# A change to a kernel

A Trainium2 kernel in raw Bass. Each change is traced through the code before it is run; then its result is given, and at the end why.

## The inputs

From the reference program:

~~~python
D_MODEL = 1024
BATCH = 1
SEQ = 1024
DEPTH = 2
CHUNK = 64
Q_BLOCK = 128
ROPE_THETA = 10000.0
NORM_EPS = 1e-6
SUBLN_EPS = 1e-5
N_A_LAYERS = DEPTH // 2
N_B_LAYERS = DEPTH - N_A_LAYERS
MLA_HEADS = D_MODEL // 128
MLA_NOPE = 128
MLA_ROPE = 64
MLA_V = 128
MLA_Q_LORA = 3 * D_MODEL // 8
MLA_KV_LORA = D_MODEL // 4
DIFF_HEADS = D_MODEL // 128
DIFF_HEAD_DIM = 64
DIFF_V_DIM = 2 * DIFF_HEAD_DIM
D_FF = 11 * D_MODEL // 4
CONV_WIDTH = 3
kernel_name = "yoco_mla_diffattn_convffn_trunk"
_drawn_inputs = setup_inputs
def setup_inputs(seed: int = 0) -> dict:
    key = jax.random.key(seed)
    ks = iter(jax.random.split(key, 32))
    def w(shape, fan_in):
        return jax.random.normal(next(ks), shape, jnp.float32) * fan_in ** -0.5
    def gain(shape):
        return 1.0 + 0.02 * jax.random.normal(next(ks), shape, jnp.float32)
    d_lat = MLA_Q_LORA + MLA_KV_LORA + MLA_ROPE
    x = jax.random.normal(next(ks), (BATCH, SEQ, D_MODEL), jnp.float32)
    return {
        "x": x,
        "g_attn_pre": gain((DEPTH, D_MODEL)),
        "g_attn_post": gain((DEPTH, D_MODEL)),
        "g_ffn_pre": gain((DEPTH, D_MODEL)),
        "g_ffn_post": gain((DEPTH, D_MODEL)),
        "mla_w_down": w((N_A_LAYERS, D_MODEL, d_lat), D_MODEL),
        "mla_g_q_lat": gain((N_A_LAYERS, MLA_Q_LORA)),
        "mla_w_uq": w((N_A_LAYERS, MLA_Q_LORA, MLA_HEADS * (MLA_NOPE + MLA_ROPE)), MLA_Q_LORA),
        "mla_g_kv_lat": gain((N_A_LAYERS, MLA_KV_LORA)),
        "mla_w_ukv": w((N_A_LAYERS, MLA_KV_LORA, MLA_HEADS * (MLA_NOPE + MLA_V)), MLA_KV_LORA),
        "mla_w_o": w((N_A_LAYERS, MLA_HEADS * MLA_V, D_MODEL), MLA_HEADS * MLA_V),
        "shared_g_kv": gain((D_MODEL,)),
        "shared_w_kv": w((D_MODEL, DIFF_HEADS * (2 * DIFF_HEAD_DIM + DIFF_V_DIM)), D_MODEL),
        "diff_w_q": w((N_B_LAYERS, D_MODEL, DIFF_HEADS * 2 * DIFF_HEAD_DIM), D_MODEL),
        "diff_lambda": 0.1 * jax.random.normal(next(ks), (N_B_LAYERS, 4, DIFF_HEAD_DIM), jnp.float32),
        "diff_g_subln": gain((N_B_LAYERS, DIFF_V_DIM)),
        "diff_w_o": w((N_B_LAYERS, DIFF_HEADS * DIFF_V_DIM, D_MODEL), DIFF_HEADS * DIFF_V_DIM),
        "ffn_w_up": w((DEPTH, D_MODEL, 2 * D_FF), D_MODEL),
        "ffn_conv_w": w((DEPTH, CONV_WIDTH, 2 * D_FF), CONV_WIDTH),
        "ffn_conv_b": 0.01 * jax.random.normal(next(ks), (DEPTH, 2 * D_FF), jnp.float32),
        "ffn_w_down": w((DEPTH, D_FF, D_MODEL), D_FF),
    }
def setup_inputs(seed=0):
    import zlib
    import numpy as np
    out = dict(_drawn_inputs(seed))
    spreads = {}
    factors = {'g_ffn_post': 3.647,
     'mla_g_q_lat': 2.969,
     'shared_g_kv': 15.326,
     'diff_g_subln': 40.328,
     'ffn_conv_b': 4.783}
    for name, (base, spread) in spreads.items():
        noise = np.random.default_rng([zlib.crc32(name.encode()), seed]).standard_normal(out[name].shape)
        drawn = base * np.exp(spread * noise) if base else spread * noise
        out[name] = __import__('jax').numpy.asarray(drawn.astype(out[name].dtype))
    for name, factor in factors.items():
        out[name] = (out[name] * factor).astype(out[name].dtype)
    return out
~~~

## The kernel

This version passes the check below. Parts that the changes do not touch are left out, as marked.

~~~python
import math
from contextlib import ExitStack
import concourse.bass as bass
from concourse import mybir
F32 = mybir.dt.float32
F32R = mybir.dt.float32r
BF16 = mybir.dt.bfloat16
ALU = mybir.AluOpType
ACT = mybir.ActivationFunctionType
AX = mybir.AxisListType
P = 128
T = 1024
D = 1024
KT = D // P
HB = 512
HEADS = D // 128
PAIRS = HEADS // 2
DFF = 11 * D // 4
HT = DFF // P
QT = 3 * D // 8 // P
KVT = D // 4 // P
LT = QT + KVT + 1
GROUPS = HT // 2
NJ = T // 256
# ... lines 25 to 43 left out
_at = 0
for _name, _n in [("attn_pre0", KT), ("attn_post0", KT), ("ffn_pre0", KT), ("ffn_post0", KT),
                  ("attn_pre1", KT), ("attn_post1", KT), ("ffn_pre1", KT), ("ffn_post1", KT),
                  ("kv", KT), ("q_lat", QT), ("kv_lat", KVT), ("subln", 1)]:
# ... lines 48 to 125 stand in the diff
            count[sort] = count.get(sort, 0) + 1
        if s[0] == "C" and s[2] != "V" and s[3] == 1 and rotated(s):
            count["W"] = count.get("W", 0) + 1
    return out, count
def rotated(s):
    return s[-1] is not None and s[0] == "C" and (s[2] == "E" or ROT["kind"] == "diff")
ROT = {"kind": "mla"}
class Body:
    def __init__(self, kind, order):
        ROT["kind"] = kind
        self.steps, self.n = numbered(order)
        self.release = {}
        for s, c in self.steps:
            if s[0] == "C":
                for u in s[4]:
                    self.release[u] = c.get("C", 0) + 1
    def get(self, k):
# ... lines 143 to 150 stand in the diff
def total(bs, k):
    return bs[0].get(k) + (PAIRS - 1) * bs[1].get(k) + bs[2].get(k)
def trunk(nc, xT, W, small, conv, lam_in, cos_in, sin_in, consts, outT):
    ctx = ExitStack()
    with ctx:
# ... lines 156 to 182 left out
        m["mla"] = dict(
            K=[at("mk0", 12, 2, F32R), at("mk1", 36, 2, F32R)],
            Q=[at("mq0", 14, 2, F32R), at("mq1", 38, 2, F32R)],
            E=at("mqe", 40, 2, F32R), V=at("mv", 22, 4, F32R, [P, 2, KT, 256]),
            PT=at("mpt", 34, 2, F32R), prob=at("mprob", 42, 4), prob1=None,
            raw=at("mraw", 46, 1), t1=at("mt1", 47, 1), sw=at("msw", 48, 1),
            cos=at("mcos", 49, 1), sin=at("msin", 50, 1), ost=at("most", 26, 2, F32R))
        m["diff"] = dict(
            K=[at("dk0", 28, 2, F32R), at("dk1", 30, 2, F32R)],
            Q=[at("dq0", 32, 2, F32R), at("dq1", 34, 2, F32R)],
            V=at("dv", 22, 4, F32R, [P, 2, KT, 256]),
            PT=at("dpt", 26, 2, F32R), prob=at("dprob", 36, 4), prob1=at("dprob1", 40, 2),
# ... lines 195 to 219 left out
        def bank(b, n=1):
            return ps[:, b * HB:(b + n) * HB]
        o_dram = nc.dram_tensor("o_dram", (HEADS, P, 2048), F32, kind="Internal").ap()
        x_dram = nc.dram_tensor("x_dram", (P, KT * T), F32, kind="Internal").ap()
        def sem(name):
            return ctx.enter_context(nc.semaphore(name))
        w_loaded = [sem("w_loaded0"), sem("w_loaded1")]
        w_gained = sem("w_gained")
        w_hi_done, w_split = sem("w_hi_done"), sem("w_split")
        consts_in, mask_in, table_in, par_in, conv_in, x_in, x_spilled, x_out, lam_loaded = (sem(n) for n in (
            "consts_in", "mask_in", "table_in", "par_in", "conv_in", "x_in", "x_spilled", "x_out", "lam_loaded"))
        consts_ready, lam_step, lam_exp = sem("consts_ready"), sem("lam_step"), sem("lam_exp")
        mask_ready, eps_set, lam_mul_done, lam_diff = (sem(n) for n in (
            "mask_ready", "eps_set", "lam_mul_done", "lam_diff"))
        proj_done, proj_out = sem("proj_done"), sem("proj_out")
        a_sq, ss_add, a_stat, a_ln, a_rstd = (sem(n) for n in ("a_sq", "ss_add", "a_stat", "a_ln", "a_rstd"))
        a_normed, x_new, x_sq, x_stat, x_ln, x_rstd = (sem(n) for n in (
            "a_normed", "x_new", "x_sq", "x_stat", "x_ln", "x_rstd"))
        h_f, h_hi, h_lo = sem("h_f"), sem("h_hi"), sem("h_lo")
        l_sq, l_stat, l_ln, l_rstd, l_norm, l_hi, l_lo, l_swap, l_rot1, l_rot2 = (sem(n) for n in (
            "l_sq", "l_stat", "l_ln", "l_rstd", "l_norm", "l_hi", "l_lo", "l_swap", "l_rot1", "l_rot2"))
        sc_done, sc_max, sc_exp, m_rec, m_one, m_done = (sem(n) for n in (
            "sc_done", "sc_max", "sc_exp", "m_rec", "m_one", "m_done"))
        t_done, t_hi, t_lo, pv_done, o_copied, o_sq, o_ln, o_rstd, o_hi, o_lo = (sem(n) for n in (
# ... lines 244 to 250 stand in the diff
        block = ctx.enter_context(nc.Block())
        CH = {"lat": 0}
        CH["mla"] = 2 * LT
        CH["wo0"] = CH["mla"] + total(MLA_B, "C")
# ... lines 255 to 261 stand in the diff
        ASQ0 = {"wo0": 0, "ffn0": 2 * KT, "wo1": 3 * KT, "ffn1": 5 * KT}
        def slot_of(kind, name, parity):
            if kind == "mla":
                return {"E": 1}.get(name, 1 - parity)
            return {"K": 0, "Q": 1}[name]
        def unit_of(kind, prologue, s):
            name, parity = s[2], s[1]
            if kind == "mla":
                if prologue:
                    return 1 if name == "E" else 0
                return {"V": 0, "E": 3}.get(name, 1 + parity)
            if prologue:
                return 0 if name == "K" else 1
            return {"V": 0, "K": 2 + 2 * parity, "Q": 3 + 2 * parity}[name]
        def counts(kind, body, i):
            pro, mid, _ = KINDS[kind]
# ... lines 278 to 286 stand in the diff
        def gain(name, k):
            c = SMALL[name] + k
            return par[:, c:c + 1]
        def half_of(t, k, half):
            return t[:, k, half * HB:(half + 1) * HB]
        def products(pe, out, pairs, done):
            n = len(pairs)
            for i, (wh, wl, xh, xl) in enumerate(pairs):
                pe.matmul(out, wh, xh, start=i == 0, stop=False)
                pe.matmul(out, wh, xl, start=False, stop=False)
                last = pe.matmul(out, wl, xh, start=False, stop=i == n - 1)
            last.then_inc(done, 1)
# ... lines 299 to 301 left out
        def _(sp):
# ... lines 303 to 314 left out
        def _(pool):
# ... lines 316 to 333 left out
            def norm_help(n, first=False, tails=True):
# ... lines 335 to 340 left out
                def tail(i, half, k):
                    pool.wait_ge(h_hi, n * 16 + i + 1)
                    pool.tensor_tensor(half_of(h, 2 * k + 1, half), hf[:, 0, (i % 2) * HB:(i % 2 + 1) * HB],
                                       half_of(h, 2 * k, half).bitcast(F32), ALU.subtract).then_inc(h_lo, 1)
# ... lines 345 to 357 left out
            def attention(kind, before, norm=None):
                u0, ch = UNIT0[kind], CH[kind]
                pro, mid, end = KINDS[kind]
# ... lines 361 to 378 left out
                def body(i, b, n_units, skip):
                    cb = c1 + i * mid.get("C")
                    for u in range(skip, n_units):
                        if u >= 2:
                            free = (proj_done, cb + b.release[u - 2])
                        else:
                            free = (proj_done, cb - mid.get("C") + mid.release[nu - 2 + u])
# ... lines 386 to 394 left out
            def out_product(name, before):
                u0, ch = UNIT0[name], CH[name]
                for u in range(2):
                    split(u, u0 + u, before[u])
                with pool.Fori(1, KT // 2) as q:
                    free = pairs_free(ch, q - 1)
# ... lines 401 to 403 left out
            def ffn(layer, before):
# ... lines 405 to 430 left out
            with pool.Fori(1, LT // 2) as q:
                free = pairs_free(0, q - 1)
                for u in range(2):
                    split(u, 2 * q + u, free[u])
            before = attention("mla", pairs_free(0, LT // 2 - 1))
            before = out_product("wo0", before)
            before = ffn(0, before)
            pool.wait_ge(par_in, 16)
            before = attention("diff", before, norm=2)
            before = out_product("wo1", before)
            before = ffn(1, before)
            norm_help(4, tails=False)
        @block.tensor
        def _(pe):
# ... lines 445 to 456 left out
            def pair_of_units(unit, ch, first_bank_use, norm):
                for half in range(2):
                    for u in range(2):
                        if half == 0:
                            pe.wait_ge(w_split, unit + u + 1)
                        if not first_bank_use:
                            pe.wait_ge(proj_out, ch + 2 * half + u - 3)
                        todo = []
                        for k in range(KT):
                            if norm is not None:
                                wait_h(norm, half, k)
# ... lines 468 to 473 left out
                            last = pe.matmul(out, wl, xh, start=False, stop=final)
                        last.then_inc(proj_done, 1)
            def latents():
# ... lines 477 to 479 left out
                for t in range(QT + KVT):
                    for half in range(2):
                        pe.wait_ge(l_sq, t + 1)
                        pe.matmul(bank((4 if t < QT else 6) + half), ones[:, :], half_of(lat_sq, t % 2, half),
                                  start=t in (0, QT), stop=t in (QT - 1, QT + KVT - 1)).then_inc(l_stat, 1)
            def attention(kind):
                b = m[kind]
                pro, mid, end = KINDS[kind]
# ... lines 488 to 494 stand in the diff
                            o = out[:, tt * 256:(tt + 1) * 256]
                            prs = []
                            if mla:
# ... lines 498 to 508 left out
                            for i, (wh, wl, xh, xl) in enumerate(prs):
                                pe.matmul(o, wh, xh, start=i == 0, stop=False)
                                pe.matmul(o, wh, xl, start=False, stop=False)
                                last = pe.matmul(o, wl, xh, start=False, stop=i == n - 1)
                        last.then_inc(proj_done, 1)
# ... lines 514 to 516 left out
                    if mla:
                        src, k0, kn = {"K": (ckv, QT, KVT), "Q": (cq, 0, QT), "E": (cq, 0, QT)}[name]
                    else:
                        src, k0, kn = h, 0, KT
                    prs = []
                    for k in range(kn):
                        if prologue and not mla:
                            wait_h(2, part, k)
                        wh, wl = blk(slot, k0 + k)
                        prs.append((wh, wl, half_of(src, 2 * k, part), half_of(src, 2 * k + 1, part)))
                    products(pe, out, prs, proj_done)
                def steps(body, i):
                    n0 = counts(kind, body, i)
                    ch = CH[kind] - att0(kind, "C") + n0["C"]
# ... lines 531 to 537 stand in the diff
                            _, parity, j, q, comp = s
                            L = 256 * (j + 1)
                            first = j == 0 and q == 0 and comp == 0
                            t = cc["S"]
# ... lines 542 to 548 stand in the diff
                            for lo in range(0, L, HB):
                                hi_ = min(L, lo + HB)
                                kc = slice(lo, hi_)
                                out = ps[:, 2 * (t % 2) * HB + lo:2 * (t % 2) * HB + hi_]
                                Q, K = b["Q"][parity], b["K"][parity]
                                if mla:
                                    terms = [(Q[:, 0, qc], K[:, 0, kc]), (Q[:, 0, qc], K[:, 1, kc]),
                                             (Q[:, 1, qc], K[:, 0, kc])]
                                    E = b["E"]
# ... lines 558 to 566 left out
                                order = terms + rope
                                for n, (lh, rh) in enumerate(order):
                                    last = pe.matmul(out, lh, rh, start=n == 0, stop=n == len(order) - 1)
                                    if n == 0 and masked:
                                        mo = ps[:, 2 * (t % 2) * HB + L - 256:2 * (t % 2) * HB + L]
                                        pe.matmul(mo, mask_q[mrows, q * P:(q + 1) * P], mask_k[mrows, :],
                                                  start=False, stop=False)
# ... lines 574 to 584 stand in the diff
                        elif s[0] == "P":
                            _, parity, j, g = s
                            if j == 0 and parity == 0:
                                pe.wait_ge(proj_out, ch + 4)
                            pe.wait_ge(t_lo, n0["P"] + cc["P"] + 1)
                            if g == 0 and (j, parity) != (0, 0):
                                pe.wait_ge(o_lo if mla else o_copied, 2 * NJ * i + NJ * parity + j)
                            r = cc["P"] % 2
                            V = b["V"]
                            vc = slice(parity * P, (parity + 1) * P)
                            out = bank(7)[:, 0:256]
                            for e in range(2):
                                k = 2 * g + e
                                pc = slice(r * HB + e * 256, r * HB + (e + 1) * 256)
                                ph, pl = b["PT"][:, 0, pc], b["PT"][:, 1, pc]
                                pe.matmul(out, V[:, 0, k, vc], ph, start=k == 0, stop=False)
                                pe.matmul(out, V[:, 0, k, vc], pl, start=False, stop=False)
                                last = pe.matmul(out, V[:, 1, k, vc], ph, start=False, stop=k == 2 * j + 1)
# ... lines 603 to 609 stand in the diff
                steps(pro, 0)
                with pe.Fori(0, PAIRS - 1) as i:
                    steps(mid, i)
                steps(end, PAIRS - 1)
# ... lines 614 to 619 stand in the diff
                with pe.Fori(1, KT // 2) as q:
                    pair_of_units(UNIT0[name] + 2 * q, CH[name] + 4 * q, False, None)
            def ffn(layer):
                u0, up0, dn0 = UNIT0[f"ffn{layer}"], 4 * HT * layer, 8 * GROUPS * layer
                c0, h0 = 2 * HT * layer, HT * layer
                def up(n, unit, slots, wait):
                    for half in range(2):
                        for u in range(2):
# ... lines 628 to 631 left out
                            for k in range(KT):
                                wait_h(2 * layer + 1, half, k)
# ... lines 634 to 638 left out
                                last = pe.matmul(out, wl, xh, start=False, stop=k == KT - 1)
                            last.then_inc(up_done, 1)
                def down(g, par_, part, unit, slot):
                    pe.wait_ge(w_split, unit + 1)
                    pe.wait_ge(hid_lo, h0 + 2 * g + 2)
                    for f4 in range(4):
# ... lines 645 to 647 left out
                        for half in range(2):
                            out = bank(4 + 2 * (f % 2) + half)
                            for k in range(2):
# ... lines 651 to 655 left out
                                last = pe.matmul(out, wl, xh, start=False, stop=k == 1)
# ... lines 657 to 697 left out
        def _(act):
# ... lines 699 to 702 left out
            def x_norm(n, first=False, heads=True):
# ... lines 704 to 712 left out
                def head(i, half, k):
# ... lines 714 to 732 left out
            def latents():
# ... lines 734 to 745 left out
                for t in range(QT + KVT):
                    act.wait_ge(l_norm, t + 1)
                    dst = cq[:, 2 * t, :] if t < QT else ckv[:, 2 * (t - QT), :]
                    act.activation(dst, lat[:, t, :], ACT.Copy).then_inc(l_hi, 1)
                act.wait_ge(l_rot2, 1)
                act.activation(kpe[:, 0, :], lat[:, LT - 1, :], ACT.Copy).then_inc(l_hi, 1)
# ... lines 752 to 755 left out
            def attention(kind):
                b = m[kind]
                pro, mid, end = KINDS[kind]
                mla = kind == "mla"
                nth = 0 if mla else 1
                def steps(body, i, first=0, stop=None):
                    n0 = counts(kind, body, i)
                    ch = CH[kind] - att0(kind, "C") + n0["C"]
                    o0 = 2 * NJ * PAIRS * nth
# ... lines 765 to 771 stand in the diff
                            nxt = 1 - parity
                            act.wait_ge(proj_done, n + 1)
                            if name == "V":
                                act.activation(b["V"][:, 0, 2 * part:2 * part + 2, :],
                                               src.rearrange("p (t n) -> p t n", t=2), ACT.Copy).then_inc(c_act, 1)
                            elif name == "E" or not mla:
                                if part == 0:
                                    act.wait_ge(swap_in, 64 * (n0["W"] + cc["W"]))
                                act.activation(half_of(b["raw"], 0, part), src, ACT.Copy).then_inc(c_act, 1)
                                if part == 1:
                                    act.wait_ge(c_act, n0["A"] + cc["A"] + 1)
                                    act.wait_ge(r_lo, n0["R"] + cc["R"])
                                    swap(b["sw"], b["raw"], 0, swap_in)
                            else:
                                act.activation(half_of(b[name][nxt], 0, part), src, ACT.Copy,
                                               scale=MLA_SCALE if name == "Q" else 1.0).then_inc(c_act, 1)
                        elif s[0] == "R":
                            name = s[2]
                            act.wait_ge(r_sum, n0["R"] + cc["R"] + 1)
                            if name == "E":
                                act.wait_ge(sc_done, n0["S"] + cc["S"])
# ... lines 793 to 795 left out
                            act.activation(dst[:, 0, :], b["t1"][:, 0, :], ACT.Copy, scale=scale).then_inc(r_hi, 1)
                        elif s[0] == "S":
                            _, parity, j, q, comp = s
                            t, L = cc["S"], 256 * (j + 1)
                            act.wait_ge(sc_max, n0["S"] + t + 1)
                            e = (2 * j + q) % 4
                            dst = b["prob"][:, e, 0:L] if comp == 0 else b["prob1"][:, q, 0:L]
                            act.activation(dst, ps[:, 2 * (t % 2) * HB:2 * (t % 2) * HB + L], ACT.Exp,
                                           bias=nb[:, t % 8:t % 8 + 1],
                                           accum_out=sums[:, 2 * e + comp:2 * e + comp + 1]).then_inc(sc_exp, 1)
# ... lines 806 to 812 stand in the diff
                                act.wait_ge(pv_done, n0["P"] + cc["P"] + 1)
                                if mla:
                                    store_head(body, i, parity, j, bank(7)[:, 0:256], o0)
                                else:
                                    act.activation(b["o32"][:, 0, (j % 2) * 256:(j % 2) * 256 + 256],
                                                   bank(7)[:, 0:256], ACT.Copy).then_inc(o_copied, 1)
                                    act.wait_ge(o_copied, 2 * NJ * i + NJ * parity + j + 1)
# ... lines 820 to 822 left out
                        elif s[0] == "N":
# ... lines 824 to 827 left out
                            act.wait_ge(proj_out, n + 1)
                            store_head(body, i, parity, j, b["o32"][:, 0, (j % 2) * 256:(j % 2) * 256 + 256], o0)
                def store_head(body, i, parity, j, src, o0):
                    hh = 2 * i + parity
                    cols = slice(j * 256, (j + 1) * 256)
                    if body is end and (mla or parity == 1):
# ... lines 834 to 854 stand in the diff
            def out_squares(layer):
                ch, c0 = CH[f"wo{layer}"], SQ0[f"wo{layer}"]
                def pair(q):
                    for n in range(4):
                        half, u = n // 2, n % 2
                        act.wait_ge(proj_out, ch + 4 * q + n + 1)
# ... lines 861 to 868 left out
            def ffn(layer):
                up0, c0, h0 = 4 * HT * layer, 2 * HT * layer, HT * layer
                def tile(n, tp, hp, k):
# ... lines 872 to 880 left out
                    act.activation(hid[:, 4 * hp + 2 * k, :], tg[:, 2 * tp, :], ACT.Copy).then_inc(hid_hi, 1)
                act.wait_ge(conv_in, 16 * (layer + 1))
                tile(0, 0, 0, 0)
                tile(1, 1, 0, 1)
                with act.Fori(0, (GROUPS - 1) // 2) as mm:
# ... lines 886 to 892 stand in the diff
                        act.wait_ge(ss_add, s0 + f - 1)
                    act.activation(sq[:, f % 2, :], a[:, f, :], ACT.Square).then_inc(a_sq, 1)
            act.dma_start(x[:, :, :].rearrange("p k n -> p (k n)"), xT).then_inc(x_in, 16)
            act.dma_start(par[:, :], small).then_inc(par_in, 16)
            act.dma_start(ident[:, :], consts[:, 0:128]).then_inc(consts_in, 16)
            act.dma_start(cst[:, 0, 0:512], consts[:, 128:640]).then_inc(mask_in, 16)
            act.dma_start(lam_raw[:, :], lam_in).then_inc(lam_loaded, 16)
            act.dma_start(cv[:, :], conv[0, :, :]).then_inc(conv_in, 16)
            b = m["mla"]
            act.dma_start(b["cos"][:, 0, :], cos_in).then_inc(table_in, 16)
# ... lines 903 to 908 stand in the diff
            latents()
            attention("mla")
            act.wait_ge(pv_done, total(MLA_B, "P"))
            act.wait_ge(o_lo, 2 * NJ * PAIRS)
# ... lines 913 to 927 left out
            act.wait_ge(o_lo, 2 * 2 * NJ * PAIRS)
# ... lines 929 to 935 left out
        def _(dve):
# ... lines 937 to 998 left out
            def attention(kind):
                b = m[kind]
                pro, mid, end = KINDS[kind]
                mla = kind == "mla"
                nth = 0 if mla else 1
                o0 = 2 * NJ * PAIRS * nth
                dve.wait_ge(table_in, 32 * (nth + 1))
                def tail(dst, src, hi, done, scale=1.0):
                    if scale == 1.0:
                        dve.tensor_tensor(dst, src, hi.bitcast(F32), ALU.subtract).then_inc(done, 1)
                    else:
                        dve.scalar_tensor_tensor(dst, src, scale, hi.bitcast(F32), ALU.mult, ALU.subtract
                                                 ).then_inc(done, 1)
                def store_tail(body, i, parity, j, src):
                    hh = 2 * i + parity
                    cols = slice(j * 256, (j + 1) * 256)
                    dve.wait_ge(o_hi, o0 + NJ * hh + j + 1)
                    dst = h[:, 2 * hh:2 * hh + 2, cols] if body is end and (mla or parity == 1) else b["ost"][:, :, cols]
                    tail(dst[:, 1, :], src, dst[:, 0, :], o_lo)
                def steps(body, i):
                    n0 = counts(kind, body, i)
                    ch = CH[kind] - att0(kind, "C") + n0["C"]
# ... lines 1021 to 1027 stand in the diff
                            dve.wait_ge(c_act, n0["A"] + cc["A"] + 1)
                            if name == "V":
                                v = b["V"][:, :, 2 * part:2 * part + 2, :]
                                dve.tensor_tensor(v[:, 1], src.rearrange("p (t n) -> p t n", t=2),
                                                  v[:, 0].bitcast(F32), ALU.subtract).then_inc(proj_out, 1)
                            elif name == "E" or not mla:
                                dve.wait_ge(r_lo, n0["R"] + cc["R"])
                                dve.tensor_tensor(half_of(b["t1"], 0, part), src, half_of(b["cos"], 0, part),
                                                  ALU.mult).then_inc(proj_out, 1)
# ... lines 1037 to 1040 left out
                        elif s[0] == "R":
                            name = s[2]
                            r = n0["R"] + cc["R"]
                            dve.wait_ge(swap_in, 64 * (n0["W"] + cc["W"]))
# ... lines 1045 to 1055 left out
                        elif s[0] == "S":
                            _, parity, j, q, comp = s
                            t, L = cc["S"], 256 * (j + 1)
                            dve.wait_ge(sc_done, n0["S"] + t + 1)
                            dve.tensor_reduce(nb[:, t % 8:t % 8 + 1], ps[:, 2 * (t % 2) * HB:2 * (t % 2) * HB + L],
                                              AX.X, ALU.max, negate=True).then_inc(sc_max, 1)
# ... lines 1062 to 1069 stand in the diff
                            if mla:
                                dve.tensor_scalar(b["prob"][:, e, 0:L], b["prob"][:, e, 0:L], rec[:, 2 * e:2 * e + 1], None,
                                                  ALU.mult).then_inc(m_done, 1)
                            else:
                                dve.tensor_scalar(b["prob1"][:, q, 0:L], b["prob1"][:, q, 0:L], rec[:, 2 * e + 1:2 * e + 2],
                                                  lamb[:, 0:1], ALU.mult, ALU.mult).then_inc(m_one, 1)
                                dve.wait_ge(m_one, mm - att0("diff", "M") + 1)
                                dve.scalar_tensor_tensor(b["prob"][:, e, 0:L], b["prob"][:, e, 0:L], rec[:, 2 * e:2 * e + 1],
                                                         b["prob1"][:, q, 0:L], ALU.mult, ALU.add
                                                         ).then_inc(m_done, 1)
                        elif s[0] == "T":
# ... lines 1081 to 1087 stand in the diff
                                store_tail(body, i, parity, j, bank(7)[:, 0:256])
                        elif s[0] == "N":
                            j = s[2]
                            dve.wait_ge(o_rstd, n0["N"] + cc["N"] + 1)
                            o = b["o32"][:, 0, (j % 2) * 256:(j % 2) * 256 + 256]
                            r = b["osq"][:, 0, 512 + (j % 2) * 256:512 + (j % 2) * 256 + 256]
                            dve.scalar_tensor_tensor(o, o, lamb[:, 1:2], r, ALU.mult, ALU.mult
                                                     ).then_inc(proj_out, 1)
# ... lines 1096 to 1100 left out
            def out_product(layer):
                ch, c0, q0 = CH[f"wo{layer}"], SQ0[f"wo{layer}"], ASQ0[f"wo{layer}"]
                dve.wait_ge(o_lo, 2 * NJ * PAIRS * (layer + 1))
                dve.memset(ss[:, :, :], 0.0).then_inc(ss_add, 1)
                dve.wait_ge(ss_add, c0)
                with dve.Fori(0, KT // 2) as q:
                    for n in range(4):
                        half, u = n // 2, n % 2
                        dve.wait_ge(proj_done, ch + 4 * q + n + 1)
                        dve.tensor_copy(a[:, bass.ds(2 * q + u, 1), half * HB:(half + 1) * HB]
                                        .rearrange("p a n -> p (a n)"), bank(2 * half + u)).then_inc(proj_out, 1)
# ... lines 1112 to 1115 left out
            def ffn(layer):
                c0, h0, d0 = 2 * HT * layer, HT * layer, 8 * GROUPS * layer
# ... lines 1118 to 1159 left out
                s0, q0 = SQ0[f"ffn{layer}"], ASQ0[f"ffn{layer}"]
# ... lines 1161 to 1198 left out
def kernel(**inputs):
# ... lines 1200 to 1203 left out
    get = {k: np.asarray(v) for k, v in inputs.items()}
# ... lines 1205 to 1236 left out
    def ffn(layer):
# ... lines 1238 to 1241 left out
        def part(g, half):
# ... lines 1243 to 1291 left out
    for name, v in zip(_INS, (xT, W, small, conv, lam, cos, sin, consts)):
        v = np.ascontiguousarray(v, dtype=f)
        arrays["in_" + name] = v
        args.append(nc.dram_tensor("in_" + name, v.shape, F32, kind="ExternalInput").ap())
# ... lines 1296 to 1300 left out
~~~

## The check

Each version is built for the chip and then run in the instruction-level simulator with its race detector on. The run must end, and the outputs must be finite and agree with the reference within bounds. A version can fail by a data race, a semaphore race, a deadlock, NaN or inf, wrong values, a read of memory that it has not written, or a refusal by the build. The simulator fills memory that was never written with NaN and refuses most reads of bytes that still belong to an earlier tile.

## Change 1, to the kernel above

~~~diff
--- before.py
+++ after.py
@@ -48,78 +48,110 @@
     SMALL[_name] = _at
     _at += _n
 NSMALL = _at
-def head_order(kind, parity, last):
+def pair_order(kind, last):
     comps = 1 if kind == "mla" else 2
-    v_chunks, chunks, late = [], [], []
-    if kind == "mla":
+    order, pending, norms = [], [], []
+    def fill(step):
+        order.append(step)
+        if step[0] == "S":
+            order.extend(pending)
+            pending.clear()
+            if step[4] == comps - 1:
+                pending.append(("M",) + step[1:4])
+    for parity in range(2):
+        more = not (parity == 1 and last)
+        nxt = 1 - parity
+        def scores(head, j):
+            return [("S", head, j, q, c) for q in range(2) for c in range(comps)]
+        def c(name, part, units=()):
+            return ("C", parity, name, part, units)
+        rounds = [scores(parity, 1), scores(parity, 2), scores(parity, 3), scores(nxt, 0) if more else []]
+        work = [[], [], [], []]
         if parity == 0:
-            v_chunks = [("C", "V", n, (0,) if n == 3 else ()) for n in range(4)]
-        if not (parity == 1 and last):
+            free = (0,) if kind == "mla" else (0, 1)
+            work[0] = [c("V", n, free if n == 3 else ()) for n in range(4)]
+        if more and kind == "mla":
             u = 1 + parity
-            chunks = [("C", "K", 0, ()), ("C", "K", 1, ()), ("C", "Q", 0, ()), ("C", "Q", 1, (u,))]
-        if parity == 1 and not last:
-            chunks += [("C", "E", 0, ()), ("C", "E", 1, (3,))]
-            late = [("R", "E")]
-    else:
-        if parity == 0:
-            v_chunks = [("C", "V", n, (0, 1) if n == 3 else ()) for n in range(4)]
-        if not (parity == 1 and last):
+            early = [c("K", 0), c("K", 1), c("Q", 0), c("Q", 1, (u,))]
+            if parity == 0:
+                work[1], work[2] = early[:2], early[2:]
+            else:
+                work[0], work[1] = early[:2], early[2:]
+                if not last:
+                    work[2] = [c("E", 0), c("E", 1, (3,))]
+                    work[3] = [("R", parity, "E")]
+        elif more:
             u = 2 + 2 * parity
-            chunks = [("C", "K", 0, ()), ("C", "K", 1, (u,)), ("R", "K"),
-                      ("C", "Q", 0, ()), ("C", "Q", 1, (u + 1,)), ("R", "Q")]
-    order = []
-    def take(n):
-        while chunks and n > 0:
-            c = chunks.pop(0)
-            order.append(c)
-            n -= c[0] == "C"
-    norm = []
-    for r in range(NJ + 1):
-        scores = [("S", r, q, c) for q in range(2) for c in range(comps)] if r < NJ else []
-        groups = list(range(r)) if r else []
-        steps = max(len(scores), len(groups))
-        for k in range(steps):
-            if k < len(scores):
-                s = scores[k]
-                order.append(s)
-                if s[2] == 1 and s[3] == 0:
-                    order.append(("M", r, 0))
-            if r == 0 and v_chunks:
-                for _ in range(2 if comps == 1 else 1):
-                    if v_chunks:
-                        order.append(v_chunks.pop(0))
-            if k < len(groups):
-                order.append(("T", r - 1, groups[k]))
-                take(1)
-                order.append(("P", r - 1, groups[k]))
-                if groups[k] == r - 1 and comps == 2:
-                    norm.append(r - 1)
-            elif r > 0 or parity == 1:
-                if comps == 2 and k == 2 and r < 3:
-                    take(1)
-            if norm and k >= 1 and groups and k > groups[-1]:
-                order.append(("N", norm.pop(0)))
-        if r < NJ:
-            order.append(("M", r, 1))
-        if r == NJ - 1:
-            order += late if not chunks else []
-            late = late if chunks else []
-    while norm:
-        order.append(("N", norm.pop(0)))
-    take(99)
-    order += late
-    return [(s[0], parity) + s[1:] for s in order]
+            ks = [c("K", 0), c("K", 1, (u,))]
+            qs = [("R", parity, "K"), c("Q", 0), c("Q", 1, (u + 1,))]
+            if parity == 0:
+                work[1], work[2], work[3] = ks, qs, [("R", parity, "Q")]
+            else:
+                work[0], work[1], work[2] = ks, qs, [("R", parity, "Q")]
+        before = None
+        for r in range(NJ):
+            sc, wk, fills = list(rounds[r]), list(work[r]), []
+            if r == NJ - 1:
+                fills += wk
+                wk = []
+            while sc or wk:
+                if sc:
+                    fills.append(sc.pop(0))
+                if wk:
+                    fills.append(wk.pop(0))
+            beats = r + 1
+            for g in range(r + 1):
+                part = fills[len(fills) * g // beats:len(fills) * (g + 1) // beats]
+                lead = 1 if g == 0 else 0
+                if g == 0 and part and part[0][0] == "R":
+                    lead = 2
+                for f in part[:lead]:
+                    fill(f)
+                if g == 0:
+                    order.extend(pending_of(pending, parity, r))
+                order.append(("T", parity, r, g))
+                for f in part[lead:]:
+                    fill(f)
+                if before is not None:
+                    order.append(before)
+                    if norms:
+                        order.append(norms.pop(0))
+                    if comps == 2 and before[2] == before[3]:
+                        norms.append(("N",) + before[1:3])
+                before = ("P", parity, r, g)
+        order.append(before)
+        if comps == 2:
+            norms.append(("N",) + before[1:3])
+    order.extend(pending)
+    order.extend(norms)
+    return order
+def pending_of(pending, parity, j):
+    due = [m_ for m_ in pending if m_[1:3] == (parity, j)]
+    for m_ in due:
+        pending.remove(m_)
+    return due
 def prologue_order(kind):
     if kind == "mla":
-        return [("C", 1, "K", 0, ()), ("C", 1, "K", 1, ()), ("C", 1, "Q", 0, ()), ("C", 1, "Q", 1, (0,)),
-                ("C", 1, "E", 0, ()), ("C", 1, "E", 1, (1,)), ("R", 1, "E")]
-    return [("C", 1, "K", 0, ()), ("C", 1, "K", 1, (0,)), ("R", 1, "K"),
-            ("C", 1, "Q", 0, ()), ("C", 1, "Q", 1, (1,)), ("R", 1, "Q")]
+        steps = [("C", 1, "K", 0, ()), ("C", 1, "K", 1, ()), ("C", 1, "Q", 0, ()), ("C", 1, "Q", 1, (0,)),
+                 ("C", 1, "E", 0, ()), ("C", 1, "E", 1, (1,)), ("R", 1, "E")]
+        return steps + [("S", 0, 0, 0, 0), ("S", 0, 0, 1, 0), ("M", 0, 0, 0), ("M", 0, 0, 1)]
+    steps = [("C", 1, "K", 0, ()), ("C", 1, "K", 1, (0,)), ("R", 1, "K"),
+             ("C", 1, "Q", 0, ()), ("C", 1, "Q", 1, (1,)), ("R", 1, "Q")]
+    return steps + [("S", 0, 0, 0, 0), ("S", 0, 0, 0, 1), ("S", 0, 0, 1, 0), ("M", 0, 0, 0),
+                    ("S", 0, 0, 1, 1), ("M", 0, 0, 1)]
 def numbered(order):
-    count, out = {}, []
+    count, out, scores, norms = {}, [], {}, {}
     for s in order:
         k = "C" if s[0] == "N" else s[0]
-        out.append((s, dict(count)))
+        c = dict(count)
+        if s[0] == "S":
+            scores[s[1:4]] = c.get("S", 0) + 1
+        elif s[0] == "M":
+            c["need"] = scores[s[1:4]]
+            norms[s[1:4]] = c.get("M", 0) + 1
+        elif s[0] == "T":
+            c["need"] = norms.get((s[1], s[2], 1), 0)
+        out.append((s, c))
         count[k] = count.get(k, 0) + 1
         sort = "N" if s[0] == "N" else "A" if s[0] == "C" else None
         if sort:
@@ -143,8 +175,8 @@
         return self.n.get(k, 0)
 def bodies(kind):
     pro = Body(kind, prologue_order(kind))
-    mid = Body(kind, head_order(kind, 0, False) + head_order(kind, 1, False))
-    end = Body(kind, head_order(kind, 0, True) + head_order(kind, 1, True))
+    mid = Body(kind, pair_order(kind, False))
+    end = Body(kind, pair_order(kind, True))
     return pro, mid, end
 MLA_B = bodies("mla")
 DIFF_B = bodies("diff")
@@ -244,7 +276,7 @@
             "t_done", "t_hi", "t_lo", "pv_done", "o_copied", "o_sq", "o_ln", "o_rstd", "o_hi", "o_lo"))
         c_act, swap_in, r_sin, r_sum, r_hi, r_lo = (sem(n) for n in (
             "c_act", "swap_in", "r_sin", "r_sum", "r_hi", "r_lo"))
-        o_stored, o_loaded = sem("o_stored"), sem("o_loaded")
+        o_stored, o_loaded, o_moved = sem("o_stored"), sem("o_loaded"), sem("o_moved")
         up_done, dn_done, tap2, tap1, conv_done, silu_done, hid_f, hid_hi, hid_lo, acc_zero, acc_done = (
             sem(n) for n in ("up_done", "dn_done", "tap2", "tap1", "conv_done", "silu_done", "hid_f",
                              "hid_hi", "hid_lo", "acc_zero", "acc_done"))
@@ -255,7 +287,7 @@
         CH["diff"] = CH["wo0"] + 2 * KT
         CH["wo1"] = CH["diff"] + total(DIFF_B, "C")
         KINDS = {"mla": MLA_B, "diff": DIFF_B}
-        STORED = {"mla": HEADS - 2, "diff": HEADS - 1}
+        STORED = HEADS - 2
         X_IN = {1: 32, 2: 32, 3: 48, 4: 48}
         SQ0 = {"wo0": 1, "ffn0": 2 + 2 * KT, "wo1": 3 + 3 * KT, "ffn1": 4 + 5 * KT}
         SS = [1 + 2 * KT, 2 + 3 * KT, 3 + 5 * KT, 4 + 6 * KT]
@@ -278,9 +310,7 @@
             if body is pro:
                 return {k: att0(kind, k) for k in "SMTPRCNWA"}
             return {k: att0(kind, k) + pro.get(k) + i * mid.get(k) for k in "SMTPRCNWA"}
-        def chunk_bank(kind, body, c):
-            pro = KINDS[kind][0]
-            return bank(4 + ((0 if body is pro else pro.get("C")) + c) % 2)
+        CHUNK_BANK = 4
         def att0(kind, k):
             return 0 if kind == "mla" else total(MLA_B, k)
         NORM_TILES = [(half, k) for half in range(2) for k in range(KT)]
@@ -488,7 +518,7 @@
                 mla = kind == "mla"
                 def chunk(s, out, prologue, ch, unit):
                     _, parity, name, part, _ = s
-                    pe.wait_ge(proj_out, ch - 1)
+                    pe.wait_ge(proj_out, ch)
                     if name == "V":
                         for tt in range(2):
                             tok = slice((2 * part + tt) * P, (2 * part + tt + 1) * P)
@@ -531,7 +561,7 @@
                     un = UNIT0[kind] + (0 if body is pro else 2 + i * (4 if mla else 6))
                     for s, c in body.steps:
                         cc = {k: c.get(k, 0) for k in "SMTPRCNWA"}
-                        out_bank = chunk_bank(kind, body, cc["C"])
+                        out_bank = bank(CHUNK_BANK)
                         if s[0] == "C":
                             chunk(s, out_bank, body is pro, ch + cc["C"], un + unit_of(kind, body is pro, s))
                         elif s[0] == "S":
@@ -542,7 +572,7 @@
                             if first:
                                 pe.wait_ge(proj_out, ch + cc["C"])
                                 pe.wait_ge(r_lo, n0["R"] + cc["R"])
-                            if not (j == 0 and q * (1 if mla else 2) + comp < 2):
+                            if not (body is pro and mla):
                                 pe.wait_ge(sc_exp, n0["S"] + t - 1)
                             rows = slice(64 * (parity if mla else comp), 64 * (parity if mla else comp) + 64)
                             qc = slice(j * 256 + q * P, j * 256 + (q + 1) * P)
@@ -574,11 +604,11 @@
                             last.then_inc(sc_done, 1)
                         elif s[0] == "T":
                             _, parity, j, g = s
-                            pe.wait_ge(m_done, n0["M"] + 8 * parity + 2 * (j + 1))
+                            pe.wait_ge(m_done, n0["M"] + c["need"])
                             for e in range(2):
                                 for q in range(2):
                                     k = 2 * g + e
-                                    last = pe.transpose(bank(6)[:, (2 * e + q) * P:(2 * e + q + 1) * P],
+                                    last = pe.transpose(bank(5 + cc["T"] % 2)[:, (2 * e + q) * P:(2 * e + q + 1) * P],
                                                         b["prob"][:, (2 * j + q) % 4, k * P:(k + 1) * P],
                                                         ident[:, :])
                             last.then_inc(t_done, 1)
@@ -603,7 +633,7 @@
                             last.then_inc(pv_done, 1)
                         elif s[0] == "N":
                             pe.wait_ge(o_sq, n0["N"] + cc["N"] + 1)
-                            pe.wait_ge(proj_out, ch + cc["C"] - 1)
+                            pe.wait_ge(proj_out, ch + cc["C"])
                             jj = s[2]
                             pe.matmul(out_bank[:, 0:256], ones[:, :], b["osq"][:, 0, (jj % 2) * 256:(jj % 2) * 256 + 256],
                                       start=True, stop=True).then_inc(proj_done, 1)
@@ -614,6 +644,8 @@
             def out_product(layer):
                 name = f"wo{layer}"
                 pe.wait_ge(o_loaded, 16 * (layer + 1))
+                if layer == 1:
+                    pe.wait_ge(o_moved, 16)
                 pe.wait_ge(o_lo, 2 * NJ * PAIRS * (layer + 1))
                 pe.wait_ge(proj_out, CH[name])
                 pair_of_units(UNIT0[name], CH[name], True, None)
@@ -765,7 +797,7 @@
                     for s, c in body.steps[first:stop]:
                         cc = {k: c.get(k, 0) for k in "SMTPRCNWA"}
                         n = ch + cc["C"]
-                        src = chunk_bank(kind, body, cc["C"])
+                        src = bank(CHUNK_BANK)
                         parity = s[1]
                         if s[0] == "C":
                             name, part = s[2], s[3]
@@ -806,7 +838,7 @@
                         elif s[0] == "T":
                             r = cc["T"] % 2
                             act.wait_ge(t_done, n0["T"] + cc["T"] + 1)
-                            act.activation(b["PT"][:, 0, r * HB:(r + 1) * HB], bank(6), ACT.Copy).then_inc(t_hi, 1)
+                            act.activation(b["PT"][:, 0, r * HB:(r + 1) * HB], bank(5 + r), ACT.Copy).then_inc(t_hi, 1)
                         elif s[0] == "P":
                             _, parity, j, g = s
                             if g == j:
@@ -834,21 +866,26 @@
                         act.activation(h[:, 2 * hh, cols], src, ACT.Copy).then_inc(o_hi, 1)
                         return
                     if j == 0:
-                        act.wait_ge(o_stored, 16 * (1 + hh + (STORED["mla"] if nth else 0)))
+                        act.wait_ge(o_stored, 16 * (1 + hh + (STORED if nth else 0)))
                     act.activation(b["ost"][:, 0, cols], src, ACT.Copy).then_inc(o_hi, 1)
                     if j == NJ - 1:
                         act.wait_ge(o_lo, o0 + NJ * (hh + 1))
+                        if body is end:
+                            act.dma_start(h[:, 2 * hh:2 * hh + 2, :].bitcast(F32),
+                                          b["ost"][:, :, :].bitcast(F32)).then_inc(o_moved, 16)
+                            return
                         act.dma_start(o_dram[bass.ds(hh, 1) if not isinstance(hh, int) else slice(hh, hh + 1), :, :]
                                       .rearrange("a p n -> p (a n)"),
                                       b["ost"][:, :, :].bitcast(F32).rearrange("p t n -> p (t n)")).then_inc(o_stored, 16)
                 steps(pro, 0)
                 with act.Fori(0, PAIRS - 1) as i:
                     steps(mid, i)
-                ne = STORED[kind]
+                ne = STORED
                 cut = next(k for k, (s, c) in enumerate(end.steps) if s[:3] == ("M", 1, 1))
+                scores_by_then = counts(kind, end, PAIRS - 1)["S"] + end.steps[cut][1]["S"]
                 steps(end, PAIRS - 1, 0, cut)
-                act.wait_ge(o_stored, 16 * (1 + ne + (STORED["mla"] if nth else 0)))
-                act.wait_ge(sc_done, att0(kind, "S") + (PAIRS - 1) * mid.get("S") + end.get("S") // 2 + 1)
+                act.wait_ge(o_stored, 16 * (1 + ne + (STORED if nth else 0)))
+                act.wait_ge(sc_done, scores_by_then)
                 act.dma_start(h[:, 0:2 * ne, :].bitcast(F32).rearrange("p (a t) n -> p a (t n)", t=2),
                               o_dram[0:ne, :, :].rearrange("a p n -> p a n")).then_inc(o_loaded, 16)
                 steps(end, PAIRS - 1, cut, len(end.steps))
@@ -886,7 +923,8 @@
                     for g in range(2):
                         for k in range(2):
                             tile(4 * mm + 2 + 2 * g + k, k, 1 - g, k)
-                d0, s0, q0 = 8 * GROUPS * (layer + 1) - 8, SQ0[f"ffn{layer}"], 0
+                d0, s0 = 8 * GROUPS * (layer + 1) - 8, SQ0[f"ffn{layer}"]
+                act.preload_act_table_set("natural_log_exp_and_others")
                 for f in range(KT):
                     act.wait_ge(acc_done, d0 + f + 1)
                     if f >= 2:
@@ -903,6 +941,7 @@
             act.dma_start(b["sin"][:, 0, :], sin_in).then_inc(table_in, 16)
             act.nop().then_inc(o_stored, 16)
             act.wait_ge(eps_set, 2)
+            act.preload_act_table_set("natural_log_exp_and_others")
             act.wait_ge(lam_step, 2)
             act.activation(lamb[:, 2:4], lamb[:, 0:2], ACT.Exp).then_inc(lam_exp, 1)
             x_norm(0, first=True)
@@ -1021,7 +1060,7 @@
                     for s, c in body.steps:
                         cc = {k: c.get(k, 0) for k in "SMTPRCNWA"}
                         n = ch + cc["C"]
-                        src = chunk_bank(kind, body, cc["C"])
+                        src = bank(CHUNK_BANK)
                         parity = s[1]
                         if s[0] == "C":
                             name, part = s[2], s[3]
@@ -1062,8 +1101,7 @@
                         elif s[0] == "M":
                             _, parity, j, q = s
                             e, L, mm = (2 * j + q) % 4, 256 * (j + 1), n0["M"] + cc["M"]
-                            per = NJ * 2 * (1 if mla else 2)
-                            dve.wait_ge(sc_exp, n0["S"] + per * parity + (2 * j + q + 1) * (1 if mla else 2))
+                            dve.wait_ge(sc_exp, n0["S"] + c["need"])
                             w = 1 if mla else 2
                             dve.reciprocal(rec[:, 2 * e:2 * e + w], sums[:, 2 * e:2 * e + w]).then_inc(m_rec, 1)
                             dve.wait_ge(m_rec, mm + 1)
@@ -1081,7 +1119,7 @@
                             r = cc["T"] % 2
                             dve.wait_ge(t_hi, n0["T"] + cc["T"] + 1)
                             rc = slice(r * HB, (r + 1) * HB)
-                            tail(b["PT"][:, 1, rc], bank(6), b["PT"][:, 0, rc], t_lo)
+                            tail(b["PT"][:, 1, rc], bank(5 + r), b["PT"][:, 0, rc], t_lo)
                         elif s[0] == "P" and mla:
                             _, parity, j, g = s
                             if g == j:
~~~

### Trace

1. Hunks in order.
   - `head_order` becomes `pair_order`: one list per pair, with scores one round ahead and P one beat behind T.
   - `prologue_order` gains the j=0 scores and M steps.
   - `numbered` adds `need`.
   - `mid` and `end` use the new order.
   - Semaphore `o_moved` is new, and `STORED` is 6 for both kinds.
   - Chunks and N use bank 4 only, with `proj_out` waits one higher.
   - The `sc_exp` skip is narrowed.
   - T waits on `need` and alternates banks 5 and 6; ACT and DVE read `bank(5 + r)`.
   - `out_product(1)` waits on `o_moved`.
   - Diff head 6 goes from `ost` to `h` by DMA.
   - The reload wait is `scores_by_then`.
   - `q0` goes from ACT's ffn, and two table preloads are added.
   - M waits on `need`.

2. Order by hand, mla mid, parity 0.
   - Round 0 fills are S(0,1,0), V0, S(0,1,1), V1, V2, V3. The list is S(0,1,0), T(0,0,0), V0, S(0,1,1), M(0,1,0), V1, V2, V3.
   - Round 1 emits S(0,2,0), M(0,1,1), T(0,1,0), some fills, P(0,0,0), and so on.
   - Round 3 has two scores over four beats. Beat 0 has no part, so `pending_of` supplies M(0,3,1) before T(0,3,0).
   - P(0,3,3) is appended before parity 1 starts. T and P keep one sequence, 10 per head.

3. Is `need` ever wrong for T? T(0,0,0) finds no key and gets 0, so it waits for `m_done >= n0["M"]`. The prologue ends with M(0,0,1), and mid ends with `order.extend(pending)`, which emits M(0,0,1) for the next pair. T(1,0,0) has M(1,0,1) from `pending_of` or the lead score. In the last head at r=3 the part is empty, and `pending_of` emits M(1,3,1). M's own `need` is the count at the last component's S, which precedes it. Both forms hold.

4. Score banks. Totals for mla are prologue 2, mid 16, end 14, so 2+48+14=64. For diff they are 4, 32, 28. Every offset is even, so `t % 2` alternates across bodies. Score N waits `sc_exp >= N-1`, meaning exponential N-2 has left the bank. The mla prologue skips this for t=0 and 1, where banks 0-3 were last used by the latents. The prologue chunks wait for `proj_out >= CH["mla"]`=2*LT, so those banks are evacuated. `nb[t % 8]` restarts after 2 or 4 scores. The DVE write of global score 2 follows `sc_done` 3, whose PE step waited for `sc_exp >= 1`, so the old bias was consumed.

5. `prob` has four slots, e=(2j+q)%4. S(r+1) writes the other pair of slots from T(r). ACT has already waited `t_done` for the last T(r-1), the previous reader. At the head change, j=0 goes to slots 0,1 during round 3, which reads 2,3. In the diff kind `prob1[q]` has depth one. Could S(r+1,0,1) overwrite it before M(r,0) reads it? Only component 0 leads T(r,0); component 1 follows it. ACT's T step waits for `t_done`, and PE's T waited for both M steps. With an R at the front (r=3, parity 0, fills R,S,S,S,S), beat 0 holds only R. That suspicion is answered by `lead`.

6. T banks and PT slots. T n reuses the bank and slot of T n-2. P n-2 precedes T n in the list and waits `t_lo >= n-1`, and DVE's `t_lo` follows `t_hi`, so both readers of bank 5+n%2 are finished. PT slot n%2 is rewritten after `t_done` n+1. Matmuls complete in program order, so P n-2 has read it. Twenty T per body keeps parity.

7. Bank 4. Chunk c waits `proj_out >= ch+c`, so every earlier chunk or N has been evacuated. DVE's increment follows `c_act` for chunks and `o_rstd` for N, so ACT has read the bank too. No step waits for something later in the common list, so no cycle arises.

8. Bank 7 and V. P(0,0,0) has no direct `o_lo` wait. It waits `proj_out >= ch+4`, the four V chunks. All sit in round 0, before it, and with no N among the first four. DVE reaches V0 after the earlier pair's P(1,3,3), and in the diff kind ACT's `c_act` follows `o_copied`. V is overwritten only after `proj_done` of a chunk issued behind the last old P.

9. K, Q, E. mla parity 0 writes index 1 in rounds 1 and 2, after S(1,3) of the previous body. Parity 1 writes index 0 after S(0,3). R E comes first in round 3's fills, after S(1,3). ACT waits `sc_done` for all prior scores, and the next j=0 score waits `r_lo`. Diff keeps K0,K1,R K,Q0,Q1,R Q, so `raw`, `t1` and `sw` keep their guards. Weight releases remain in unit order: mla 0,1,2,3; diff (0,1),2,3,4,5.

10. N steps. N(0,3) is emitted after P(1,0,0), and N(1,0) after P(1,1,0). `o32` slot 1 is next written at P(1,1,1). Its `pv_done` depends on `t_lo` of a T after N(0,3) on DVE, so the store tail has read it. The list is empty at body end after `order.extend(norms)`.

11. Stores. Diff mid stores heads 0-5, so `o_stored` reaches 16*(1+6+6)=208. Head 6 at j=0 waits 16*(1+6+6)=208. The reload waits 208, then `scores_by_then`. The cut is at M(1,1,0), after all parity 0 scores and all end chunks, so PE's in-order completion covers reads of `h` and of index 0 of K and Q. The reload writes h tiles 0..11; the move writes 12 and 13; head 7 writes 14 and 15. These are disjoint. The move starts after `o_lo` for head 6 and after `h`'s chunk reads. Shapes are both [P,2,1024] fp32. mla returns earlier, so 16 is the exact full count.

12. Does anything overwrite diff's `ost` while the move is still reading? PE waits `o_moved` before the out product, so writes fed from it are late. ACT's own loads after attention (929 to 935) are left out, as is the place of diff's `ost`. Nothing printed shows an overlap, but no printed ACT wait on `o_moved` precedes them.

13. Remaining places. `q0` has no use in the printed ACT ffn tail. The preload names a real set, holding exp and ln; the Trainium skill says cheap functions appear in every set, so Square and Copy run under it. Whether the builder has this method is not shown. The mask wait for the earlier prologue scores is in left-out lines.

14. Weighing: orders, counts, banks and slots all close. The riskiest new access is the DMA from `ost` into `h[:, 12:14]`, closed for PE by `pe.wait_ge(o_moved, 16)`, with the unseen later loads as residue. The next riskiest is `prob1`, closed by the single lead score. The forecast is a pass.

Verdict before the run: it passes the check (chance of passing: 77 in 100).

### Result

The version passed the check.

## Why change 1 passed

A near version deadlocked:

~~~text
DeadlockException: Deadlock detected!
simulate(): machine quiescent with 41 timeline(s) still parked — deadlock:
  core 0 I-10986: parked on SemWait { wait: SyncWait { sync_type: semaphore, id: 169, ant_name: Some("o_stored"), wait_mode: sem_ge_imm, wait_value: Some(224), wait_reg: None }, receive_overhead_ns: 4 }
  core 0 I-13417: parked on SemWait { wait: SyncWait { sync_type: semaphore, id: 149, ant_name: Some("sc_exp"), wait_mode: sem_ge_imm, wait_value: Some(184), wait_reg: None }, receive_overhead_ns: 7 }
[cut]
~~~

From that version to this one (the hunks that bear on the fault; one other is left out):

~~~diff
--- before.py
+++ after.py
@@ -288,5 +288,5 @@
         CH["wo1"] = CH["diff"] + total(DIFF_B, "C")
         KINDS = {"mla": MLA_B, "diff": DIFF_B}
-        STORED = {"mla": HEADS - 2, "diff": HEADS - 1}
+        STORED = HEADS - 2
         X_IN = {1: 32, 2: 32, 3: 48, 4: 48}
         SQ0 = {"wo0": 1, "ffn0": 2 + 2 * KT, "wo1": 3 + 3 * KT, "ffn1": 4 + 5 * KT}
@@ -645,4 +645,6 @@
                 name = f"wo{layer}"
                 pe.wait_ge(o_loaded, 16 * (layer + 1))
+                if layer == 1:
+                    pe.wait_ge(o_moved, 16)
                 pe.wait_ge(o_lo, 2 * NJ * PAIRS * (layer + 1))
                 pe.wait_ge(proj_out, CH[name])
@@ -865,8 +867,12 @@
                         return
                     if j == 0:
-                        act.wait_ge(o_stored, 16 * (1 + hh + (STORED["mla"] if nth else 0)))
+                        act.wait_ge(o_stored, 16 * (1 + hh + (STORED if nth else 0)))
                     act.activation(b["ost"][:, 0, cols], src, ACT.Copy).then_inc(o_hi, 1)
                     if j == NJ - 1:
                         act.wait_ge(o_lo, o0 + NJ * (hh + 1))
+                        if body is end:
+                            act.dma_start(h[:, 2 * hh:2 * hh + 2, :].bitcast(F32),
+                                          b["ost"][:, :, :].bitcast(F32)).then_inc(o_moved, 16)
+                            return
                         act.dma_start(o_dram[bass.ds(hh, 1) if not isinstance(hh, int) else slice(hh, hh + 1), :, :]
                                       .rearrange("a p n -> p (a n)"),
@@ -875,9 +881,9 @@
                 with act.Fori(0, PAIRS - 1) as i:
                     steps(mid, i)
-                ne = STORED[kind]
+                ne = STORED
                 cut = next(k for k, (s, c) in enumerate(end.steps) if s[:3] == ("M", 1, 1))
                 scores_by_then = counts(kind, end, PAIRS - 1)["S"] + end.steps[cut][1]["S"]
                 steps(end, PAIRS - 1, 0, cut)
-                act.wait_ge(o_stored, 16 * (1 + ne + (STORED["mla"] if nth else 0)))
+                act.wait_ge(o_stored, 16 * (1 + ne + (STORED if nth else 0)))
                 act.wait_ge(sc_done, scores_by_then)
                 act.dma_start(h[:, 0:2 * ne, :].bitcast(F32).rearrange("p (a t) n -> p a (t n)", t=2),
~~~

The change moves `N(0,3)` later. At parity 1 of the diff `end` body, round 0 emits `S(1,1,1,0)` and then `M(1,1,0)`, where ACT's steps are cut. `N(0,3)`, which completes head 6 and starts its store, comes only after `P(1,0,0)` in round 1, so behind the cut. The old `head_order` finished head 6's `N` steps inside parity 0.

The near version kept `"diff": HEADS - 1`. Before running the remaining steps, ACT waited `o_stored` for 16*(1+7+6)=224, an increment only its own later `N(0,3)` could cause. The message shows exactly that 224. The `sc_exp` value 184 agrees: 64+4+96=164 scores precede `end` and 19 precede the cut, so exponential 184 is behind ACT's wait. The parked waiter is DVE's `M(1,1,1)`, whose `need` is 20; PE stops before its score with t=21, at `T(1,1,0)`, which waits for that M step.

`STORED = HEADS - 2` makes the wait 16*(1+6+6)=208, met by stores from earlier bodies. Head 6 then goes from `ost` to `h` under `if body is end`, and `pe.wait_ge(o_moved, 16)` holds the product. The deciding rule comes from code and message: ACT's listed steps run in order, so it cannot wait for its own later step.

On a chip. No chip run of this version is shown, and a pass in the simulator leaves that open.

The trace in hindsight. The forecast was right. Step 11 decided it: 208 at the reload, the disjoint tiles 0 to 11, 12 and 13, 14 and 15, and the `o_moved` wait all recount. It placed the cut at `M(1,1,0)` and step 10 placed `N(0,3)` after `P(1,0,0)`, but the two were never joined, so the self-wait that `STORED` avoids went unnamed.

Step 5 is false: "That suspicion is answered by `lead`". In diff parity 0, round 3, beat 0 holds one fill, R, so a lead of 2 takes nothing more; `pending_of` emits `M(0,3,1)` before `T(0,3,0)`.

The pass settles, for this check, step 12's doubt about overwriting `ost` and step 13's about the preload method and the mask wait; all three rested on code that is not printed.

To carry over. When a reordered step list is cut so that an engine waits between its halves, check for each awaited count that every increment comes from a step before the cut, not from that engine's own steps behind it.
